# A change to a kernel

A Trainium2 kernel in raw Bass. Each change is traced through the code before it is run; then its result is given, and at the end why.

## The inputs

From the reference program:

~~~python
D_MODEL = 1024
BATCH = 1
SEQ = 512
DEPTH = 2
HEAD_DIM = 64
FOX_HEADS = 6
DIFF_HEADS = 4
DIFF_QK_DIM = 32
DIFF_V_DIM = 64
DSA_HEADS = 6
DSA_KV_DIM = 64
IDX_HEADS = 4
IDX_DIM = 64
DSA_TOPK = 256
ROPE_THETA = 500000.0
ROPE_FRACTION = 4
Q_BLOCK = 128
NORM_EPS = 1e-6
FFN_HIDDEN = -(-8 * D_MODEL // (3 * 256)) * 256
MIX_WIDTH = FOX_HEADS * HEAD_DIM + DIFF_HEADS * DIFF_V_DIM + DSA_HEADS * HEAD_DIM
SPLIT_SIZES = (
    FOX_HEADS * HEAD_DIM,
    FOX_HEADS * HEAD_DIM,
    FOX_HEADS * HEAD_DIM,
    FOX_HEADS,
    DIFF_HEADS * 2 * DIFF_QK_DIM,
    DIFF_HEADS * 2 * DIFF_QK_DIM,
    DIFF_HEADS * DIFF_V_DIM,
    DSA_HEADS * HEAD_DIM,
    DSA_KV_DIM,
    DSA_KV_DIM,
    IDX_HEADS * IDX_DIM,
    IDX_DIM,
    IDX_HEADS,
)
IN_WIDTH = sum(SPLIT_SIZES)
DEPTH_2 = 1
CHUNK = 64
LEFT_CHUNKS = 8
BAND = LEFT_CHUNKS + 1
ATTN_HEADS = 8
D_ATTN = ATTN_HEADS * HEAD_DIM
MAX_REL = 256
REL_FUTURE = CHUNK - 1
N_REL = REL_FUTURE + MAX_REL + 1
N_BRANCH = 2
def setup_inputs(seed=0):
    out = dict(first_inputs(seed))
    for name, value in second_inputs(seed + 1).items():
        if name != "x":
            out[name + "_2"] = value
    return out
def setup_inputs(seed=0):
    import zlib
    import numpy as np
    out = dict(_drawn_inputs(seed))
    spreads = {}
    factors = {'fox_qn': 5.565,
     'fox_kn': 5.888,
     'diff_qn': 3.655,
     'diff_kn': 3.068,
     'diff_subln': 3.412,
     'dsa_qn': 8.0,
     'dsa_kn': 5.714,
     'mix_norm_gain_2': 3.372,
     'b_gate_2': 5.967,
     'q_gain_2': 8.0,
     'k_gain_2': 8.0,
     'rel_bias_2': 3.531,
     'ssm_lambda_re_2': 64.0,
     'ssm_lambda_im_2': 3.157,
     'ssm_b_re_2': 3.153,
     'ssm_b_im_2': 3.804,
     'ssm_c_re_2': 3.437,
     'ssm_c_im_2': 3.564,
     'b_glu_2': 26.963,
     'group_bias_2': 35.522,
     'expert_bias_2': 36.451,
     'ffn_norm_gain_2': 5.537}
    for name, (base, spread) in spreads.items():
        noise = np.random.default_rng([zlib.crc32(name.encode()), seed]).standard_normal(out[name].shape)
        drawn = base * np.exp(spread * noise) if base else spread * noise
        out[name] = __import__('jax').numpy.asarray(drawn.astype(out[name].dtype))
    for name, factor in factors.items():
        out[name] = (out[name] * factor).astype(out[name].dtype)
    return out
~~~

## The kernel

This version passes the check below. Parts that the changes do not touch are left out, as marked.

~~~python
import math
from contextlib import ExitStack
import concourse.bass as bass
from concourse import mybir
F32 = mybir.dt.float32
F32R = mybir.dt.float32r
ALU = mybir.AluOpType
ACT = mybir.ActivationFunctionType
AX = mybir.AxisListType.X
P = 128
SEQ = 512
TB = SEQ // P
D = 1024
KD = D // P
DEPTH = 2
# ... lines 16 to 19 left out
HEAD = 64
# ... lines 21 to 30 left out
HB = HID // P
# ... lines 32 to 38 left out
GROUPS, GROUP, STATE = 32, 16, 64
ST = GROUPS * STATE // P
# ... lines 41 to 43 left out
EXPERTS = MOE_G * MOE_E
ROUTES = MOE_G + EXPERTS
CHOSEN = 2
SPILLS = (CHOSEN * SEQ - EXPERTS) // P
# ... lines 48 to 61 left out
PAR = {name: sum(n for _, n in PARAMS[:i]) for i, (name, _) in enumerate(PARAMS)}
PAR_COLS = sum(n for _, n in PARAMS)
class Core:
# ... lines 65 to 83 stand in the diff
        count[0] += 1
        ins.then_inc(sem, 1)
        engine.wait_ge(sem, count[0])
    return link
def inverse_root(nc, link, v, root, t):
    link(nc.vector.reciprocal(root, root))
    link(nc.vector.tensor_tensor(t, root, root, ALU.mult))
    link(nc.vector.tensor_tensor(t, t, v, ALU.mult))
    link(nc.vector.tensor_scalar(t, t, -0.5, 1.5, ALU.mult, ALU.add))
    link(nc.vector.tensor_tensor(root, root, t, ALU.mult))
def pairs(engine, n, step, peel_last=False):
# ... lines 95 to 97 left out
    if turns > 0:
        with engine.Fori(0, turns) as turn:
            step(2 * turn + 2, 0, False)
# ... lines 101 to 107 stand in the diff
        gain_row = None
        if rows is not None:
            xs, gain_row, gain_row_dram = rows
        else:
            xs = core.sb(f"{name}_normed", [P, TB, D], ctx=st) if norm else src
# ... lines 113 to 115 left out
        banks = [core.psum(f"{name}_ps{b}", [P, SEQ], st) for b in range(4)]
# ... lines 117 to 125 left out
        with nc.Block() as block:
            @block.sync
            def _(sp):
                if gain is not None:
                    sp.dma_start(gain[:], gain_dram).then_inc(gain_in, 16)
                if gain_row is not None:
                    sp.dma_start(gain_row[:], gain_row_dram).then_inc(gain_in, 16)
                if ahead:
                    ahead(sp)
            if norm:
                @block.gpsimd
                def _(pool):
                    nc.gpsimd.memset(half[:], -0.5).then_inc(rooted, 1)
                    for t in range(TB):
                        pool.wait_ge(squared_dve if t % 2 else squared, t // 2 + 1)
                        s_t = ss[:, t:t + 1]
                        nc.gpsimd.tensor_scalar(s_t, s_t, 1.0 / D, NORM_EPS, ALU.mult, ALU.add).then_inc(rooted, 1)
                        pool.wait_ge(rooted, 2 * t + 2)
                        nc.gpsimd.tensor_tensor(rstd[:, t:t + 1], s_t, half[:, t:t + 1], ALU.pow).then_inc(rooted, 1)
            @block.scalar
            def _(act):
                if norm:
                    for t in range(0, TB, 2):
                        nc.scalar.activation(scratch[t][:], src[:, t, :], ACT.Square,
                                             accum_out=ss[:, t:t + 1]).then_inc(squared, 1)
                if gain is not None:
                    act.wait_ge(gain_in, 16)
                for k in range(tiles):
                    act.wait_ge(turned, k + 1)
                    if gain is None:
                        nc.scalar.copy(hi[:, k, :], banks[k % 4][:]).then_inc(hi_done, 1)
# ... lines 157 to 164 stand in the diff
                    for t in range(1, TB, 2):
                        nc.vector.tensor_tensor_reduce(out=scratch[t][:], in0=src[:, t, :], in1=src[:, t, :], scale=1.0,
                                                       scalar=0.0, op0=ALU.mult, op1=ALU.add,
                                                       accum_out=ss[:, t:t + 1]).then_inc(squared_dve, 1)
                    for t in range(TB):
                        dve.wait_ge(rooted, 2 * t + 3)
                        if gain_row is not None:
                            if t == 0:
                                dve.wait_ge(gain_in, 16)
                            nc.vector.scalar_tensor_tensor(xs[:, t, :], src[:, t, :], rstd[:, t:t + 1], gain_row[:],
                                                           ALU.mult, ALU.mult).then_inc(scaled, 1)
                        else:
                            nc.vector.tensor_scalar(xs[:, t, :], src[:, t, :], rstd[:, t:t + 1], None,
                                                    ALU.mult).then_inc(scaled, 1)
                if gain is not None:
                    dve.wait_ge(gain_in, 16)
                for k in range(tiles):
                    dve.wait_ge(hi_done, k + 1)
                    hi_k = hi[:, k, :].bitcast(F32)
                    if gain is None:
                        nc.vector.tensor_tensor(lo[:, k, :], banks[k % 4][:], hi_k, ALU.subtract).then_inc(lo_done, 1)
# ... lines 186 to 193 stand in the diff
                    last = nc.tensor.transpose(banks[k % 4][:, t * P:(t + 1) * P], xs[:, t, k * P:(k + 1) * P], ident)
                    if t == TB - 1:
                        last.then_inc(turned, 1)
                early = 4 if norm else 0
                for t in range(TB if norm else 0):
                    pe.wait_ge(scaled, t + 1)
                    for k in range(early):
                        turn(k, t)
                for k in range(early, tiles):
                    if k >= 4:
                        pe.wait_ge(lo_done, k - 3)
                    for t in range(TB):
                        turn(k, t)
class FirstChunks:
    def __init__(self, core, name, chunk_dram, ctx):
        self.core, self.dram = core, chunk_dram
        self.loaded = [core.sem(f"{name}_chunk_in{c}", ctx) for c in range(2)]
        self.hi_done = core.sem(f"{name}_chunk_hi", ctx)
        self.lo_done = core.sem(f"{name}_chunk_lo", ctx)
    def load(self, sp, c):
        sp.dma_start(self.core.raw[c][:], self.dram(c)).then_inc(self.loaded[c], 16)
    def split_hi(self, act):
        act.wait_ge(self.loaded[0], 16)
        self.core.nc.scalar.copy(self.core.w_hi[0][:], self.core.raw[0][:]).then_inc(self.hi_done, 1)
    def split_lo(self, dve):
        dve.wait_ge(self.hi_done, 1)
        self.core.nc.vector.tensor_tensor(self.core.w_lo[0][:], self.core.raw[0][:], self.core.w_hi[0][:].bitcast(F32),
                                          ALU.subtract).then_inc(self.lo_done, 1)
class NextNorm:
    def __init__(self, core, name, slots, gain_row, banks, ctx):
        self.core, self.slots, self.gain_row, self.banks = core, slots, gain_row, banks
        self.gain_in, self.squared, self.rooted, self.scaled, self.turned, self.hi_done, self.lo_done = (
            core.sem(f"{name}_{n}", ctx) for n in ("gain_in", "squared", "rooted", "scaled", "turned", "hi_done", "lo_done"))
    def load_gain(self, sp, gain_dram):
        sp.dma_start(self.gain_row, gain_dram).then_inc(self.gain_in, 16)
# ... lines 229 to 232 left out
    def square(self, act, t):
        if t >= 2:
            act.wait_ge(self.turned, 2 * (t - 1))
        self.core.nc.scalar.activation(self.slots[t % 2], self.core.x[:, t, :], ACT.Square,
                                       accum_out=self.core.norm_ss[:, t:t + 1]).then_inc(self.squared, 1)
    def root(self, pool, t):
        s_t = self.core.norm_ss[:, t:t + 1]
        pool.wait_ge(self.squared, t + 1)
        self.core.nc.gpsimd.tensor_scalar(s_t, s_t, 1.0 / D, NORM_EPS, ALU.mult, ALU.add).then_inc(self.rooted, 1)
        pool.wait_ge(self.rooted, 2 * t + 1)
        self.core.nc.gpsimd.tensor_tensor(self.core.norm_rstd[:, t:t + 1], s_t, self.core.norm_half[:, t:t + 1],
                                          ALU.pow).then_inc(self.rooted, 1)
    def scale(self, dve, t):
        if t == 0:
            dve.wait_ge(self.gain_in, 16)
        dve.wait_ge(self.rooted, 2 * t + 2)
        self.core.nc.vector.scalar_tensor_tensor(self.slots[t % 2], self.core.x[:, t, :], self.core.norm_rstd[:, t:t + 1],
                                                 self.gain_row, ALU.mult, ALU.mult).then_inc(self.scaled, 1)
    def turn(self, pe, t):
        pe.wait_ge(self.scaled, t + 1)
        if t >= 2:
            pe.wait_ge(self.lo_done, 2 * (t - 1))
        for h in range(2):
            for k in range(4):
                col = (4 * h + k) * P
                last = self.core.nc.tensor.transpose(self.banks[2 * (t % 2) + h][:, k * P:(k + 1) * P],
                                                     self.slots[t % 2][:, col:col + P], self.core.const[:, C_ID:C_ID + P])
            last.then_inc(self.turned, 1)
    def hi(self, act, t):
        for h in range(2):
            bank, hi, _ = self.half(t, h)
            act.wait_ge(self.turned, 2 * t + h + 1)
            self.core.nc.scalar.copy(hi, bank).then_inc(self.hi_done, 1)
    def lo(self, dve, t):
        for h in range(2):
            bank, hi, lo = self.half(t, h)
            dve.wait_ge(self.hi_done, 2 * t + h + 1)
            self.core.nc.vector.tensor_tensor(lo, bank, hi.bitcast(F32), ALU.subtract).then_inc(self.lo_done, 1)
# ... lines 271 to 276 stand in the diff
        raw_gu = core.raw[1], core.raw[0]
        raw_d = core.sb(f"{name}_raw_d", [P, HB, D], ctx=st)
        gain_row = core.sb(f"{name}_gain_row", [P, D], ctx=st)
        d_hi = [core.sb(f"{name}_d_hi{s}", [P, HB, D], F32R, ctx=st) for s in range(2)]
        d_lo = [core.sb(f"{name}_d_lo{s}", [P, HB, D], F32R, ctx=st) for s in range(2)]
# ... lines 282 to 284 left out
        up_ps = [[core.psum(f"{name}_up{m}{b}", [P, SEQ], st) for b in range(HB)] for m in range(2)]
# ... lines 286 to 297 left out
        norm = NextNorm(core, f"{name}_norm", [raw_d[:, n, :] for n in range(2)], gain_row[:],
                        [up_ps[m][b] for b in range(HB) for m in range(2)], st)
        first = FirstChunks(core, f"{name}_next", next_chunk, st)
        with nc.Block() as block:
            @block.sync
            def _(sp):
# ... lines 304 to 314 left out
                norm.load_gain(sp, next_gain)
                pairs(sp, groups, step)
                sp.wait_ge(lo_done, 3 * (groups - 1) + 1)
                for c in range(2):
                    first.load(sp, c)
# ... lines 320 to 325 stand in the diff
                return ((raw_gu[0][:], gu_hi[s][0][:], gu_lo[s][0][:]), (raw_gu[1][:], gu_hi[s][1][:], gu_lo[s][1][:]),
                        (raw_d[:], d_hi[s][:], d_lo[s][:]))
# ... lines 328 to 471 left out
NORMED = (1, 2, 3, 4, 6, 7, 9, 10)
# ... lines 473 to 491 left out
    return (16, 17, 19)[p], 18, HEAD * m, HEAD * (m + 1)
def mixer(core, w, layer):
# ... lines 494 to 499 stand in the diff
    with ExitStack() as st:
# ... lines 501 to 504 left out
        o_flat = core.sb("mix_out", [P, TB * D], ctx=st)
# ... lines 506 to 509 left out
        root = [core.sb(f"mix_root{p}", [P, TB * 8], ctx=st) for p in range(len(NORMED))]
# ... lines 511 to 542 left out
        def sem(name):
            return core.sem(f"mix_{name}", st)
        par_in, w_loaded = sem("par_in"), [sem("w_in0"), sem("w_in1")]
        norm = NextNorm(core, "n2", [sqk[:].rearrange("p t d -> p (t d)")[:, n * D:(n + 1) * D] for n in range(2)],
                        fqk[:].rearrange("p t h d -> p (t h d)")[:, 0:D], [s_ps[0], s_ps[1], s_ps[2], t_ps[0]], st)
# ... lines 548 to 590 left out
        with nc.Block() as block:
            @block.sync
            def _(sp):
                sp.dma_start(par[:], w["params"][layer].partition_broadcast(P)).then_inc(par_in, 16)
                sp.dma_start(core.lam_init[:], w["lam"][layer].partition_broadcast(P)).then_inc(par_in, 16)
                sp.dma_start(core.gain_t[:], w["gain_t"][layer]).then_inc(par_in, 16)
                for c in range(2, MIX_CHUNKS):
                    if c >= 3:
                        sp.wait_ge(lo_done, split(c - 2, 1))
                    sp.dma_start(w_raw[c % 2][:], w["w_mix"][layer, c]).then_inc(w_loaded[c % 2], 16)
                sp.wait_ge(unit_turned, 2 * FOX)
                norm.load_gain(sp, w["ffn_norm"][layer].partition_broadcast(P))
                for c, part in ((MIX_CHUNKS, "w_gate"), (MIX_CHUNKS + 1, "w_up")):
                    sp.wait_ge(lo_done, split(c - 2, 1))
                    sp.dma_start(w_raw[c % 2][:], w[part][layer, 0]).then_inc(w_loaded[c % 2], 16)
                sp.wait_ge(w_loaded[(MIX_CHUNKS + 1) % 2], 16 * ((MIX_CHUNKS + 1) // 2))
            @block.gpsimd
            def _(pool):
                def split_lo(c, h):
                    s = c % 2
                    cols = slice(h * HALF, (h + 1) * HALF)
                    pool.wait_ge(hi_done, split(c, h))
                    nc.gpsimd.tensor_tensor(w_lo[s][:, cols], w_raw[s][:, cols], w_hi[s][:, cols].bitcast(F32),
                                            ALU.subtract).then_inc(lo_done, 1)
# ... lines 615 to 630 left out
                                            ALU.subtract).then_inc(unit_lo, 1)
                nc.gpsimd.memset(half[:], -0.5).then_inc(ones, 1)
# ... lines 633 to 641 stand in the diff
                        split_lo(p + 3, h)
                for u in range(4):
# ... lines 644 to 660 left out
            def _(act):
                def split_hi(c, h):
                    s = c % 2
                    cols = slice(h * HALF, (h + 1) * HALF)
                    if h == 0:
                        if c >= 2:
                            act.wait_ge(w_loaded[s], 16 * (c // 2))
                            act.wait_ge(*chunk_used(c - 2))
                    nc.scalar.copy(w_hi[s][:, cols], w_raw[s][:, cols]).then_inc(hi_done, 1)
                def heads_out(c, t, b, col, count):
                    src = b[:, col:col + count * HEAD].rearrange("p (h d) -> p h d", d=HEAD)
# ... lines 672 to 698 left out
                def square(p):
                    v, heads, d = group(p)
                    act.wait_ge(evicted, TB * (NORMED[p] + 1))
                    if p:
                        act.wait_ge(sq_summed, p)
                    sq = squares[:, 0:TB * heads * d].rearrange("p (t h d) -> p t h d", t=TB, d=d)
                    nc.scalar.activation(sq, v, ACT.Square).then_inc(squared, 1)
                def unit_out_of(u):
# ... lines 707 to 714 left out
                    nc.scalar.activation(unit_in[u % 2][0:r, :], bank("unit", u)[0:r, :], ACT.Copy,
                                         scale=core.gain_t[0:r, col:col + 1]).then_inc(unit_out, 1)
                def relu_of(i):
                    for h in range(IDX):
# ... lines 719 to 722 left out
                        nc.scalar.activation(relu[m % 2][:, 0:(i + 1) * P], s_ps[m % 3][:, 0:(i + 1) * P], ACT.Relu,
                                             scale=HEAD ** -0.5).then_inc(relued, 1)
                def exp(n):
# ... lines 726 to 731 left out
                    nc.scalar.activation(prob[i][:], s_ps[n % 3][:, 0:(i + 1) * P], ACT.Exp, bias=neg_max[:, i:i + 1],
                                         scale=-1.0, accum_out=row_sum[a % 2][:, i:i + 1]).then_inc(exped, 1)
# ... lines 734 to 740 left out
                for c in range(3):
# ... lines 742 to 750 left out
                    if c == 1:
# ... lines 752 to 754 left out
                        nc.scalar.activation(e[:], e[:], ACT.Exp, scale=-1.0).then_inc(logged, 1)
# ... lines 756 to 804 left out
            def _(dve):
# ... lines 806 to 820 left out
                def sum_squares(p):
# ... lines 822 to 824 left out
                    nc.vector.tensor_reduce(root[p][:, 0:TB * heads], sq, AX, ALU.add).then_inc(sq_summed, 1)
                def normalise(p):
# ... lines 827 to 830 left out
                    if NORMED[p] >= 6:
# ... lines 832 to 835 left out
                        for h0, count, name in parts:
                            turn = v[:, :, h0:h0 + count, 0:d // 4]
                            gain = par[:, PAR[name]:PAR[name] + d // 4].unsqueeze(1).unsqueeze(1)
# ... lines 839 to 923 left out
                for i in BLK:
                    diag = top[i][:, i * P:(i + 1) * P]
                    nc.vector.tensor_tensor(diag, diag, const[:, C_ROPE - P:C_ROPE], ALU.add).then_inc(masked, 1)
# ... lines 927 to 994 left out
            def _(pe):
# ... lines 996 to 1048 left out
                def score(n):
# ... lines 1050 to 1054 left out
                    rows, cols = slice(r0, r1), slice(i * P, (i + 1) * P)
# ... lines 1056 to 1058 left out
                    nc.tensor.matmul(s, u_hi[q][rows, cols], u_lo[k][rows, 0:width], start=False, stop=True).then_inc(scored, 1)
# ... lines 1060 to 1154 left out
                for t in range(1, TB):
                    norm.turn(pe, t)
def first_block(core, w, layer):
    with ExitStack() as lay:
        with ExitStack() as mix:
            core.par = core.sb("par", [P, PAR_COLS], ctx=mix)
            core.lam_init = core.sb("lam_init", [P, 2], ctx=mix)
            core.gain_t = core.sb("gain_t", [P, 6], ctx=mix)
# ... lines 1163 to 1169 stand in the diff
TWO_PI_HI = 6.28125
TWO_PI_LO = TWO_PI - TWO_PI_HI
ROUND = 1.5 * 2 ** 23
PI_EDGE = 3.1415925
CH = 8
# ... lines 1175 to 1182 left out
POWERS = CH + 1
# ... lines 1184 to 1191 left out
REL_AT = {32: 0, 33: 1, 34: 2, REL_LAST: 3}
def second_mixer(core, w):
# ... lines 1194 to 1199 stand in the diff
        u_t = core.sb("u2_t", [P, SQT, SEQ], ctx=st)
        squares = core.sb("squares2", [P, TB * W2_COLS], ctx=st)
        root = [core.sb(f"root2_{p}", [P, TB * 4], ctx=st) for p in range(4)]
# ... lines 1203 to 1270 left out
        def sem(name):
            return core.sem(f"two_{name}", st)
# ... lines 1273 to 1327 left out
        with nc.Block() as block:
            @block.sync
            def _(sp):
# ... lines 1331 to 1335 left out
                for n in range(2):
                    sp.dma_start(step[n * STATE:(n + 1) * STATE, :],
                                 w["log_step2"][n].partition_broadcast(STATE)).then_inc(rates_in, 16)
# ... lines 1339 to 1345 left out
                def zero_rows(first, last):
                    for b in range(first, min(last, BLOCKS)):
                        sp.dma_start(core.moe_in[b * P:(b + 1) * P, :], w["zero"].partition_broadcast(P)).then_inc(emptied, 16)
                load(2)
                sp.dma_start(par2[:], w["params2"].partition_broadcast(P)).then_inc(par_in, 16)
                sp.dma_start(feature2[:], w["feature2"]).then_inc(par_in, 16)
# ... lines 1352 to 1368 left out
                for i in range(CH):
                    rows = slice(i * GROUP, (i + 1) * GROUP)
                    sp.dma_start(within[rows], core.spread.rearrange("(g c) n -> c g n", c=GROUP)[:, :, i * GROUP:i * GROUP + P]).then_inc(within_in, 16)
# ... lines 1372 to 1393 left out
                for t in range(TB):
                    for c in range(2):
                        sp.dma_start(x_old[t][c], core.x_save[:, t * D + c * 512:t * D + (c + 1) * 512]).then_inc(x_back, 16)
# ... lines 1397 to 1399 left out
            def _(pool):
                def split_lo(c, h):
                    s = c % 2
                    cols = slice(h * HALF, (h + 1) * HALF)
                    pool.wait_ge(hi_done, split(c, h))
                    nc.gpsimd.tensor_tensor(w_lo[s][:, cols], w_raw[s][:, cols], w_hi[s][:, cols].bitcast(F32),
                                            ALU.subtract).then_inc(lo_done, 1)
                def norm_root(p):
                    pool.wait_ge(sq_summed, p + 1)
                    nc.gpsimd.tensor_scalar(root[p][:], root[p][:], 1.0 / HEAD, NORM_EPS, ALU.mult, ALU.add).then_inc(rooted, 1)
                    pool.wait_ge(rooted, 2 * p + 1)
                    nc.gpsimd.tensor_tensor(root[p][:], root[p][:], half[:], ALU.pow).then_inc(rooted, 1)
# ... lines 1412 to 1423 left out
                def mask_bias(j):
                    diag = bias[j % 2][:, SEQ - P:SEQ]
                    pool.wait_ge(bias_in[j % 2], 16 * (j // 2 + 1))
                    nc.gpsimd.tensor_tensor(diag, diag, const[:, C_CHUNK:C_CHUNK + P], ALU.add).then_inc(bias_done, 1)
# ... lines 1428 to 1434 stand in the diff
                norm_root(1)
                for h in range(2):
                    split_lo(6, h)
                norm_root(2)
                for h in range(2):
                    split_lo(7, h)
                for h in range(2):
                    split_lo(8, h)
# ... lines 1443 to 1473 left out
            def _(act):
                def split_hi(c, h):
                    s = c % 2
                    cols = slice(h * HALF, (h + 1) * HALF)
                    if h == 0:
                        if c >= 2:
                            act.wait_ge(w_loaded[s], 16 * (c // 2))
                            act.wait_ge(summed, sums[last_of(c - 2)])
                    nc.scalar.copy(w_hi[s][:, cols], w_raw[s][:, cols]).then_inc(hi_done, 1)
# ... lines 1483 to 1493 left out
                def evict_gate(f):
# ... lines 1495 to 1500 left out
                    nc.scalar.activation(gate(f), bank("gate", f)[:], ACT.Identity,
                                         bias=feature2[:, F_GATE + f:F_GATE + f + 1]).then_inc(gate_out, 1)
                def square(p):
                    act.wait_ge(qkv_out, TB * (p + 1))
                    if p:
                        act.wait_ge(sq_summed, p)
                    nc.scalar.activation(squares[:].rearrange("p (t d) -> p t d", t=TB), heads_of(p), ACT.Square).then_inc(squared, 1)
# ... lines 1508 to 1510 left out
                def evict_unit(u):
# ... lines 1512 to 1517 left out
                    nc.scalar.activation(unit_in[u % 2], bank("unit", u)[:], ACT.Copy,
                                         scale=gain_t[:, u % 2:u % 2 + 1]).then_inc(unit_out, 1)
                def exp(n):
# ... lines 1521 to 1526 left out
                    nc.scalar.activation(prob[i], s_ps[n % 3][:, 0:(i + 1) * P], ACT.Exp, bias=neg_max[:, i:i + 1],
                                         scale=-1.0, accum_out=row_sum[a % 2][:, i:i + 1]).then_inc(exped, 1)
# ... lines 1529 to 1536 left out
                nc.scalar.activation(mag_ch[:], mag[:], ACT.Exp, scale=1.0 * CH).then_inc(exped0, 1)
# ... lines 1538 to 1540 left out
                nc.scalar.activation(hs, ang, ACT.Sin, scale=0.5).then_inc(sined, 1)
# ... lines 1542 to 1550 left out
                for n in range(2):
                    rows = slice(n * STATE, (n + 1) * STATE)
                    nc.scalar.copy(b_diag[rows, :, :, n * GROUP:(n + 1) * GROUP].rearrange("p m i c -> p (m i) c"),
                                   bb[rows].rearrange("p m i c -> p (m i) c")).then_inc(b_out, 1)
# ... lines 1555 to 1604 left out
                for n in range(REL_LAST + 1):
# ... lines 1606 to 1621 left out
                    if n in REL_GLU:
                        f = REL_GLU[n]
                        act.wait_ge(summed, sums["glu", f])
                        nc.scalar.activation(glu_in[:, f, :], bank("glu", f)[:], ACT.Identity,
                                             bias=feature2[:, F_GLU + f:F_GLU + f + 1]).then_inc(glu_out, 1)
# ... lines 1627 to 1661 left out
            def _(dve):
# ... lines 1663 to 1678 left out
                def sum_squares(p):
                    dve.wait_ge(squared, p + 1)
                    nc.vector.tensor_reduce(root[p][:], squares[:].rearrange("p (m d) -> p m d", d=HEAD), AX, ALU.add).then_inc(sq_summed, 1)
# ... lines 1682 to 1742 left out
                shape = [P, ST, GROUP]
# ... lines 1744 to 1757 left out
                while n < POWERS:
                    m = min(n, POWERS - n)
                    shape = [P, ST, m]
# ... lines 1761 to 1773 left out
                def spread_over(mats, a, b, n):
                    shape = [P, ST, n, GROUP]
# ... lines 1776 to 1779 left out
                shape, b_re, b_im, pr, pi, other = spread_over(in_m, bb[:, 0], bb[:, 1], CH)
# ... lines 1781 to 1788 left out
                shape, c_re, c_no, pr, pi, other = spread_over(out_m, c_t[:, 0], c_t[:, 1], POWERS)
# ... lines 1790 to 1804 left out
                while n < NC:
                    shape = [P, ST, n]
# ... lines 1807 to 1902 left out
            def _(pe):
# ... lines 1904 to 1958 left out
                def inputs():
                    pe.wait_ge(in_out, 2 * SQT)
                    pe.wait_ge(u_in, 16 * CH)
                    for i in range(ST):
                        for m in range(2):
                            for n in range(2):
                                rows = slice(n * STATE, (n + 1) * STATE)
# ... lines 1966 to 1977 left out
                def outputs(h):
                    if h == 0:
                        pe.wait_ge(turned_back, 2)
                    for i in range(8 * h, 8 * h + 8):
                        for m in range(2):
                            for n in range(2):
                                rows = slice(n * STATE, (n + 1) * STATE)
# ... lines 1985 to 1993 left out
                def score(n):
                    a, i = divmod(n, TB)
                    qs, ks = a // 2 * 2 % 4, (a // 2 * 2 + 1) % 4
                    width, cols, rows = (i + 1) * P, slice(i * P, (i + 1) * P), slice(HEAD * (a % 2), HEAD * (a % 2 + 1))
# ... lines 1998 to 2002 left out
                    nc.tensor.matmul(s, u_hi[qs][rows, cols], u_lo[ks][rows, 0:width], start=False, stop=True).then_inc(scored, 1)
# ... lines 2004 to 2081 left out
class ExpertWeights:
# ... lines 2083 to 2088 left out
    def load_gu(self, sp, e, s, h):
        k0, k1 = h * KD // 2, (h + 1) * KD // 2
        src = self.w["w_e_gu2"][e].rearrange("p (k n) -> p k n", k=KD)[:, k0:k1, :]
        sp.dma_start(self.gu[s][:, k0:k1, :], src).then_inc(self.gu_in[s][h], 16)
    def load_down(self, sp, e, s):
        src = self.w["w_e_down2"][e].rearrange("p (k n) -> p k n", k=HB)
        sp.dma_start(self.down[s][:], src).then_inc(self.down_in[s], 16)
    def ahead(self, sp):
        for s in range(2):
            for h in range(2):
                self.load_gu(sp, s, s, h)
# ... lines 2100 to 2105 stand in the diff
        wlo = core.sb("route_lo", [P, KD, ROUTES], F32R, ctx=st)
        logit_t = core.sb("route_logit_t", [ROUTES, SEQ], ctx=st)
# ... lines 2108 to 2132 left out
        const = core.const
        g_exp, one_g, pos, e_sel, prob, one_1, one_2, left = (four[:, n] for n in range(8))
        g_max, g_prob, best, e_max, e_sum, p1, p2 = (one[:, n] for n in range(7))
        with nc.Block() as block:
# ... lines 2137 to 2142 stand in the diff
                n = 0
                for k in range(KD):
                    for aw, ww in ((hi, whi), (lo, whi), (hi, wlo)):
# ... lines 2146 to 2163 left out
            def _(act):
                act.wait_ge(w_in, 16)
                nc.scalar.copy(whi[:], raw[:]).then_inc(hi_done, 1)
                act.wait_ge(summed, 1)
                nc.scalar.copy(logit_t[:], t_ps[:]).then_inc(copied, 1)
                act.wait_ge(shifted, 1)
                nc.scalar.activation(g_exp, g_exp, ACT.Exp).then_inc(exped, 1)
                act.wait_ge(shifted, 2)
                nc.scalar.activation(prob, prob, ACT.Exp).then_inc(exped, 1)
            @block.vector
            def _(dve):
# ... lines 2175 to 2228 left out
                shape = [P, TB, EXPERTS]
                link(nc.vector.scalar_tensor_tensor(spilled, upto_here, P + 0.5, bcast(spill.unsqueeze(1), shape), ALU.is_gt, ALU.mult))
                tt(own, upto_here, bcast(const[:, C_OWN:C_OWN + EXPERTS].unsqueeze(1), shape), ALU.add)
# ... lines 2232 to 2235 left out
                link(nc.vector.tensor_copy(slot[:], slot_f[:]))
                shape = [1, SPILLS, EXPERTS]
                tt(spill_f[:], bcast(upto[0:1].unsqueeze(1), shape), bcast(const[0:1, C_COUNT:C_COUNT + SPILLS].unsqueeze(2), shape), ALU.is_le)
                link(nc.vector.tensor_reduce(spill_n[:], spill_f[:], AX, ALU.add))
# ... lines 2240 to 2245 stand in the diff
        gu_lo = [core.sb(f"moe_gu_lo{s}", [P, KD, 2 * HID], F32R, ctx=st) for s in range(2)]
        d_hi = [core.sb(f"moe_d_hi{s}", [P, HB, D], F32R, ctx=st) for s in range(2)]
        d_lo = [core.sb(f"moe_d_lo{s}", [P, HB, D], F32R, ctx=st) for s in range(2)]
# ... lines 2249 to 2261 left out
        x_in = [core.sem(f"moe_x_in{s}", st) for s in range(2)]
# ... lines 2263 to 2279 left out
        ident = core.const[:, C_ID:C_ID + P]
        gu_in, d_in = w_moe.gu_in, w_moe.down_in
        with nc.Block() as block:
            @block.gpsimd
            def _(pool):
                for t in range(TB):
                    for n in range(CHOSEN):
# ... lines 2287 to 2292 stand in the diff
                for b in range(2, BLOCKS):
                    s = b % 2
                    e = b if b < EXPERTS else spills[b - EXPERTS]
                    for h in range(2):
                        sp.wait_ge(gu_lo_done, 2 * (b - 2) + h + 1)
                        w_moe.load_gu(sp, e, s, h)
                    sp.wait_ge(d_lo_done, b - 1)
                    w_moe.load_down(sp, e, s)
                for s in range(2):
                    sp.wait_ge(y_out[s], 16 * len(range(s, BLOCKS, 2)))
            @block.scalar
            def _(act):
                def load_x(b):
                    s = b % 2
                    act.dma_start(xb[s], core.moe_in[b * P:(b + 1) * P, :]).then_inc(x_in[s], 16)
# ... lines 2308 to 2329 left out
                def h_hi(b):
# ... lines 2331 to 2380 left out
            def _(dve):
# ... lines 2382 to 2395 left out
                def h_lo(b):
# ... lines 2397 to 2411 left out
                def y_half(b):
# ... lines 2413 to 2417 left out
                    nc.vector.tensor_copy(y[s][:, HD:D], down_ps[1][:]).then_inc(y_dve, 1)
# ... lines 2419 to 2437 left out
            def _(pe):
                def x_turn(b):
                    s = b % 2
                    pe.wait_ge(x_in[s], 16 * (b // 2 + 1))
# ... lines 2442 to 2490 left out
                h_turn(BLOCKS - 1)
                down(BLOCKS - 1)
# ... lines 2493 to 2498 stand in the diff
        added = core.sem("moe_added", st)
        stored = core.sem("stored", st)
        out_t = out.rearrange("a (t p) d -> p (a t) d", p=P)
        with nc.Block() as block:
            @block.gpsimd
            def _(pool):
                for t in range(TB):
                    for n in range(CHOSEN):
# ... lines 2507 to 2512 stand in the diff
                    for n in range(CHOSEN):
                        dve.wait_ge(fetched[n][t], 16)
                        if n:
                            dve.wait_ge(added, CHOSEN * t + n)
                        nc.vector.scalar_tensor_tensor(x[:, t, :], got[n][t][:], share[:, n, t:t + 1], x[:, t, :],
                                                       ALU.mult, ALU.add).then_inc(added, 1)
            @block.sync
            def _(sp):
                for t in range(TB):
                    sp.wait_ge(added, CHOSEN * (t + 1))
                    sp.dma_start(out_t[:, t, :], x[:, t, :]).then_inc(stored, 16)
                sp.wait_ge(stored, 16 * TB)
def second_block(core, w, out, pers):
# ... lines 2526 to 2536 stand in the diff
            slot = core.sb("moe_slot", [P, CHOSEN, TB], mybir.dt.int32, ctx=b)
            spill_of = core.sb("moe_spill_of", [1, SPILLS], mybir.dt.int32, ctx=b)
            w_moe = ExpertWeights(core, w, b)
            with ExitStack() as r:
                hi = core.sb("e_hi", [P, KD, SEQ], F32R, ctx=r)
                lo = core.sb("e_lo", [P, KD, SEQ], F32R, ctx=r)
                gain_row = core.sb("moe_gain_row", [P, D], ctx=r)
                transpose_split(core, "m2", x, hi, lo, KD, norm=True, ahead=w_moe.ahead,
                                rows=(rows, gain_row, w["ffn_gain2"].partition_broadcast(P)))
# ... lines 2546 to 2559 stand in the diff
        core.u_save = nc.dram_tensor("u_save", [SSM, SEQ], F32, kind="Internal").ap()
        core.y_save = nc.dram_tensor("y_save", [SSM, SEQ], F32, kind="Internal").ap()
        core.spread = nc.dram_tensor("spread", [SSM, SPREAD], F32, kind="Internal").ap()
        core.moe_out = nc.dram_tensor("moe_out", [SLOTS, D], F32, kind="Internal").ap()
        pers = ctx.enter_context(ExitStack())
# ... lines 2565 to 2592 stand in the diff
    r = np.arange(P)
    c = np.zeros((P, C_COLS), f)
# ... lines 2595 to 2612 left out
def kernel(**inputs):
# ... lines 2614 to 2623 left out
    def rows(m, groups):
# ... lines 2625 to 2627 left out
    def per_feature(g):
        return g.reshape(*g.shape[:-1], -1, P).swapaxes(-1, -2)
# ... lines 2630 to 2634 left out
    for at in cols:
        part = np.concatenate([a["w_in"][:, :, n:n + m] for n, m in zip(at[::2], at[1::2])], 2)
        w_in.append(chunks(np.pad(part, ((0, 0), (0, 0), (0, MIX_WIDTH - part.shape[2]))), 1, MIX_WIDTH))
    w_in = np.concatenate(w_in, 1)
    gain_t = np.ones((DEPTH, P, 6), np.float32)
    for n, name in enumerate(("fox_qn", "fox_kn", "diff_qn", "diff_kn", "dsa_qn", "dsa_kn")):
        g = a[name].copy()
        if n >= 2:
            g[:, :g.shape[1] // 4] = 1
        gain_t[:, :HEAD if n < 2 else P, n] = np.tile(g, (1, 1 if n < 2 else P // g.shape[1]))
# ... lines 2645 to 2651 stand in the diff
    }
    b = {k[:-2]: v[0] for k, v in a.items() if k.endswith("_2")}
    rel = np.clip(np.arange(P)[:, None] - np.arange(SEQ)[None, :] + SEQ - P, -REL_FUTURE, MAX_REL) + REL_FUTURE
    def by_state(m):
        m = m.reshape(ST, P, *m.shape[2:])
# ... lines 2657 to 2659 left out
    q0, k0, v0, u0, g0, end = 0, ATTN2, 2 * ATTN2, 3 * ATTN2, 3 * ATTN2 + SSM, 3 * ATTN2 + SSM + 2 * D
# ... lines 2661 to 2688 left out
~~~

## The check

Each version is built for the chip and then run in the instruction-level simulator with its race detector on. The run must end, and the outputs must be finite and agree with the reference within bounds. A version can fail by a data race, a semaphore race, a deadlock, NaN or inf, wrong values, a read of memory that it has not written, or a refusal by the build. The simulator fills memory that was never written with NaN and refuses most reads of bytes that still belong to an earlier tile.

## Change 1, to the kernel above

~~~diff
--- before.py
+++ after.py
@@ -65,19 +65,22 @@
     def __init__(self, nc, ctx):
         self.nc, self.ctx = nc, ctx
     def sb(self, name, shape, dt=F32, ctx=None):
-        return (ctx or self.ctx).enter_context(self.nc.sbuf_tensor(name, shape, dt))
+        return (ctx or self.ctx).enter_context(self.nc.sbuf_tensor(name + self.tag, shape, dt))
     def psum(self, name, shape, ctx):
-        return ctx.enter_context(self.nc.psum_tensor(name, shape, F32))
+        return ctx.enter_context(self.nc.psum_tensor(name + self.tag, shape, F32))
     def sem(self, name, ctx):
-        s = ctx.enter_context(self.nc.semaphore(name))
+        s = ctx.enter_context(self.nc.semaphore(name + self.tag))
         self.to_clear.append(s)
         return s
+    def used_sems(self):
+        old, self.to_clear = self.to_clear, []
+        return old
     def clear(self):
-        for s in self.to_clear:
+        for s in self.used_sems():
             self.nc.gpsimd.sem_clear(s)
-        self.to_clear = []
         self.nc.all_engine_barrier()
     to_clear = []
+    tag = ""
 def chained(engine, sem):
     count = [0]
     def link(ins):
@@ -101,7 +104,7 @@
             step(2 * turn + 3, 1, False)
     for i in range(2 + 2 * max(turns, 0), n):
         step(i, i % 2, False)
-def transpose_split(core, name, src, hi, lo, tiles, gain=None, gain_dram=None, norm=False, ahead=None, rows=None, first=None):
+def transpose_split(core, name, src, hi, lo, tiles, gain=None, gain_dram=None, norm=False, ahead=None, rows=None):
     nc = core.nc
     with ExitStack() as st:
         scratch = [core.sb(f"{name}_squares{t}", [P, D], ctx=st) for t in range(TB)] if norm else None
@@ -157,8 +160,6 @@
                     else:
                         nc.scalar.activation(hi[:, k, :], banks[k % 4][:], ACT.Copy,
                                              scale=gain[:, k:k + 1]).then_inc(hi_done, 1)
-                if first:
-                    first.split_hi(act)
             @block.vector
             def _(dve):
                 if norm:
@@ -186,8 +187,6 @@
                     else:
                         nc.vector.scalar_tensor_tensor(lo[:, k, :], banks[k % 4][:], gain[:, k:k + 1], hi_k,
                                                        ALU.mult, ALU.subtract).then_inc(lo_done, 1)
-                if first:
-                    first.split_lo(dve)
             @block.tensor
             def _(pe):
                 def turn(k, t):
@@ -271,6 +270,7 @@
 def feed_forward(core, name, groups, w_gate, w_up, w_down, next_chunk, next_gain):
     nc = core.nc
     x, hi, lo = core.x, core.h_hi, core.h_lo
+    old = core.used_sems()
     with ExitStack() as st:
         gu_hi, gu_lo = ([[part[1], part[0]], [core.sb(f"{name}_gu_{p}{m}", [P, KD * HID], F32R, ctx=st) for m in range(2)]]
                         for p, part in (("hi", core.w_hi), ("lo", core.w_lo)))
@@ -320,6 +320,8 @@
                 sp.wait_ge(first.loaded[1], 16)
             @block.gpsimd
             def _(pool):
+                for s in old:
+                    nc.gpsimd.sem_clear(s)
                 for t in range(TB):
                     norm.root(pool, t)
             def parts(s):
@@ -494,6 +496,7 @@
     nc = core.nc
     par, const, x = core.par, core.const, core.x
     h_hi, h_lo, w_hi, w_lo, w_raw = core.h_hi, core.h_lo, core.w_hi, core.w_lo, core.raw
+    old = core.used_sems()
     HK = KD // 2
     HALF = MIX_WIDTH * KD // 2
     BLK = range(1, TB)
@@ -633,9 +636,12 @@
                 nc.gpsimd.memset(fqk[:, :, 0:FOX, HEAD + 1:HEAD + 2], 1.0).then_inc(ones, 1)
                 nc.gpsimd.memset(fqk[:, :, FOX:2 * FOX, HEAD:HEAD + 1], 1.0).then_inc(ones, 1)
                 pool.wait_ge(ones, 1)
-                for c in range(1, 3):
-                    for h in range(2):
-                        split_lo(c, h)
+                for h in range(2):
+                    split_lo(1, h)
+                for s in old:
+                    nc.gpsimd.sem_clear(s)
+                for h in range(2):
+                    split_lo(2, h)
                 for p in range(3):
                     norm_root(p)
                     for h in range(2):
@@ -1163,7 +1169,6 @@
             mixer(core, w, layer)
         feed_forward(core, "ffn", FFN_GROUPS, lambda g: w["w_gate"][layer, g], lambda g: w["w_up"][layer, g],
                      lambda g: w["w_down"][layer, g], lambda c: w["w_next"][layer, c], w["gain_next"][layer].partition_broadcast(P))
-        core.clear()
 G_BIAS, PAR2_COLS = 0, ROUTES
 F_GATE, F_GLU, F_D, FEATURE_COLS = 0, 2 * D // P, 2 * D // P + SQT, 2 * D // P + 2 * SQT
 TWO_PI = 2 * math.pi
@@ -1194,6 +1199,7 @@
     nc = core.nc
     const, par2, feature2 = core.const, core.par2, core.feature2
     h_hi, h_lo, w_hi, w_lo, w_raw = core.h_hi, core.h_lo, core.w_hi, core.w_lo, core.raw
+    old = core.used_sems()
     HALF = W2_COLS * KD // 2
     with ExitStack() as st:
         q_v = [core.sb(f"{n}2", [P, TB, ATTN2], ctx=st) for n in "qv"]
@@ -1428,7 +1434,11 @@
                 nc.gpsimd.memset(half[:], -0.5).then_inc(ready, 1)
                 nc.gpsimd.memset(b_diag, 0.0).then_inc(diag_set, 1)
                 pool.wait_ge(ready, 1)
-                for c in range(1, 6):
+                for h in range(2):
+                    split_lo(1, h)
+                for s in old:
+                    nc.gpsimd.sem_clear(s)
+                for c in range(2, 6):
                     for h in range(2):
                         split_lo(c, h)
                 norm_root(0)
@@ -2100,6 +2110,7 @@
             self.load_down(sp, s, s)
 def route(core, w, hi, lo, share, slot, spill_of):
     nc = core.nc
+    old = core.used_sems()
     with ExitStack() as st:
         raw = core.sb("route_raw", [P, KD, ROUTES], ctx=st)
         whi = core.sb("route_hi", [P, KD, ROUTES], F32R, ctx=st)
@@ -2137,6 +2148,10 @@
             @block.sync
             def _(sp):
                 sp.dma_start(raw[:].rearrange("p k n -> p (k n)"), w["w_route2"]).then_inc(w_in, 16)
+            @block.gpsimd
+            def _(pool):
+                for s in old:
+                    nc.gpsimd.sem_clear(s)
             @block.tensor
             def _(pe):
                 pe.wait_ge(lo_done, 1)
@@ -2240,6 +2255,7 @@
                 link(nc.vector.tensor_scalar(spill_of[:], spill_n[:], EXPERTS - 1.0, None, ALU.min))
 def experts(core, w_moe, rows, slot, spill_of):
     nc = core.nc
+    old = core.used_sems()
     HK, HD = KD // 2, D // 2
     with ExitStack() as st:
         gu_hi = [core.sb(f"moe_gu_hi{s}", [P, KD, 2 * HID], F32R, ctx=st) for s in range(2)]
@@ -2287,6 +2303,8 @@
                         nc.gpsimd.indirect_dma_start(
                             out=core.moe_in[:, :], out_offset=bass.IndirectOffsetOnAxis(ap=slot[:, n, t:t + 1], axis=0),
                             in_=rows[:, t, :], in_offset=None).then_inc(scattered, 16)
+                for s in old:
+                    nc.gpsimd.sem_clear(s)
             @block.sync
             def _(sp):
                 spills = [sp.value_load(spill_of[0:1, j:j + 1], min_val=0, max_val=EXPERTS - 1) for j in range(SPILLS)]
@@ -2493,6 +2511,7 @@
 def combine(core, share, slot, out):
     nc = core.nc
     x = core.x
+    old = core.used_sems()
     with ExitStack() as st:
         got = [[core.sb(f"moe_got{n}{t}", [P, D], ctx=st) for t in range(TB)] for n in range(CHOSEN)]
         fetched = [[core.sem(f"moe_fetched{n}{t}", st) for t in range(TB)] for n in range(CHOSEN)]
@@ -2507,6 +2526,8 @@
                         nc.gpsimd.indirect_dma_start(
                             out=got[n][t][:], out_offset=None, in_=core.moe_out[:, :],
                             in_offset=bass.IndirectOffsetOnAxis(ap=slot[:, n, t:t + 1], axis=0)).then_inc(fetched[n][t], 16)
+                for s in old:
+                    nc.gpsimd.sem_clear(s)
             @block.vector
             def _(dve):
                 for t in range(TB):
@@ -2526,11 +2547,8 @@
     nc = core.nc
     x = core.x
     with ExitStack() as blk:
-        core.par2 = core.par2_tile
-        core.feature2 = core.feature2_tile
         second_mixer(core, w)
         pers.close()
-        core.clear()
         with ExitStack() as b:
             rows = core.sb("moe_rows", [P, TB, D], ctx=b)
             share = core.sb("moe_share", [P, CHOSEN, TB], ctx=b)
@@ -2546,14 +2564,13 @@
                 route(core, w, hi, lo, share, slot, spill_of)
             experts(core, w_moe, rows, slot, spill_of)
             combine(core, share, slot, out)
-        core.clear()
 def build(nc, w, out):
     with ExitStack() as ctx:
         core = Core(nc, ctx)
         core.x = core.sb("x", [P, TB, D])
         core.const = core.sb("const", [P, C_COLS])
-        core.par2_tile = core.sb("par2", [P, PAR2_COLS])
-        core.feature2_tile = core.sb("feature2", [P, FEATURE_COLS])
+        core.par2 = core.sb("par2", [P, PAR2_COLS])
+        core.feature2 = core.sb("feature2", [P, FEATURE_COLS])
         core.norm_ss, core.norm_rstd, core.norm_half = (core.sb(f"norm_{n}", [P, TB]) for n in ("ss", "rstd", "half"))
         core.moe_in = nc.dram_tensor("moe_in", [SLOTS, D], F32, kind="Internal").ap()
         core.x_save = nc.dram_tensor("x_save", [P, TB * D], F32, kind="Internal").ap()
@@ -2565,28 +2582,64 @@
         core.h_hi, core.h_lo = (core.sb(f"h_{n}", [P, KD, SEQ], F32R, ctx=pers) for n in ("hi", "lo"))
         core.w_hi, core.w_lo = ([core.sb(f"w_{n}{s}", [P, KD * MIX_WIDTH], F32R, ctx=pers) for s in range(2)] for n in ("hi", "lo"))
         core.raw = [core.sb(f"w_raw{s}", [P, KD * MIX_WIDTH], ctx=pers) for s in range(2)]
-        with ExitStack() as st:
-            x_in = core.sem("x_in", st)
-            gain = core.sb("norm_gain", [P, KD], ctx=st)
-            first = FirstChunks(core, "start", lambda c: w["w_mix"][0, c], st)
-            def ahead(sp):
+        load_and_norm(core, w)
+        for layer in range(DEPTH):
+            core.tag = f"_{layer}"
+            first_block(core, w, layer)
+        core.tag = ""
+        second_block(core, w, out, pers)
+        core.clear()
+def load_and_norm(core, w):
+    nc = core.nc
+    with ExitStack() as st:
+        const_in = core.sem("const_in", st)
+        x_in = [core.sem(f"x_in{t}", st) for t in range(TB)]
+        half_set = core.sem("half_set", st)
+        slots = [core.sb(f"n1_slot{n}", [P, D], ctx=st) for n in range(2)]
+        gain_row = core.sb("n1_gain_row", [P, D], ctx=st)
+        norm = NextNorm(core, "n1", [s[:] for s in slots], gain_row[:], [core.psum(f"n1_ps{b}", [P, SEQ], st) for b in range(4)], st)
+        first = FirstChunks(core, "start", lambda c: w["w_mix"][0, c], st)
+        x_dram = w["x"].rearrange("a (t p) d -> p (a t) d", p=P)
+        with nc.Block() as block:
+            @block.sync
+            def _(sp):
+                for t in range(TB):
+                    sp.dma_start(core.x[:, t, :], x_dram[:, t, :]).then_inc(x_in[t], 16)
+                    if t == 0:
+                        norm.load_gain(sp, w["attn_norm"].partition_broadcast(P))
+                        sp.dma_start(core.const[:], w["const"]).then_inc(const_in, 16)
                 for c in range(2):
                     first.load(sp, c)
                 sp.wait_ge(first.loaded[1], 16)
-            with nc.Block() as block:
-                @block.sync
-                def _(sp):
-                    sp.dma_start(core.x[:], w["x"].rearrange("a (t p) d -> p (a t) d", p=P)).then_inc(x_in, 16)
-                    sp.dma_start(core.const[:], w["const"]).then_inc(x_in, 16)
-                    sp.wait_ge(x_in, 32)
-                @block.gpsimd
-                def _(pool):
-                    nc.gpsimd.memset(core.norm_half[:], -0.5)
-            transpose_split(core, "n1", core.x, core.h_hi, core.h_lo, KD, gain, w["attn_norm"], norm=True, ahead=ahead, first=first)
-            core.clear()
-        with nc.Fori(0, DEPTH) as layer:
-            first_block(core, w, layer)
-        second_block(core, w, out, pers)
+            @block.gpsimd
+            def _(pool):
+                nc.gpsimd.memset(core.norm_half[:], -0.5).then_inc(half_set, 1)
+                pool.wait_ge(half_set, 1)
+                for t in range(TB):
+                    norm.root(pool, t)
+            @block.scalar
+            def _(act):
+                for t in range(TB):
+                    act.wait_ge(x_in[t], 16)
+                    norm.square(act, t)
+                    if t >= 1:
+                        norm.hi(act, t - 1)
+                norm.hi(act, TB - 1)
+                first.split_hi(act)
+            @block.vector
+            def _(dve):
+                for t in range(TB):
+                    dve.wait_ge(x_in[t], 16)
+                    norm.scale(dve, t)
+                    if t >= 1:
+                        norm.lo(dve, t - 1)
+                norm.lo(dve, TB - 1)
+                first.split_lo(dve)
+            @block.tensor
+            def _(pe):
+                pe.wait_ge(const_in, 16)
+                for t in range(TB):
+                    norm.turn(pe, t)
 def constants():
     import numpy as np
     f = np.float32
@@ -2645,7 +2698,7 @@
     w = {
         "x": a["x"], "const": constants(), "lam": lam,
         "params": np.concatenate([a[n] for n, _ in PARAMS], 1),
-        "attn_norm": per_feature(a["attn_norm"][0]), "ffn_norm": a["ffn_norm"],
+        "attn_norm": a["attn_norm"][0], "ffn_norm": a["ffn_norm"],
         "w_mix": np.concatenate([w_in, rows(a["w_out"], MIX_OUT)], 1), "gain_t": gain_t,
         "w_gate": chunks(gu[:, :, :FFN], FFN_GROUPS, HID), "w_up": chunks(gu[:, :, FFN:], FFN_GROUPS, HID),
         "w_down": rows(a["w_down"], FFN_GROUPS),
~~~

### Trace

**Step 1. The hunks.**
- a. `Core`: names get `self.tag`; `used_sems()` hands over and empties `to_clear`; `clear()` uses it.
- b. `transpose_split` loses `first` and the two `first.split_*` calls.
- c. `feed_forward`, `mixer`, `second_mixer`, `route`, `experts`, `combine`: `old = core.used_sems()` at entry, `sem_clear` of `old` on the pool queue inside the block.
- d. `core.clear()` (clear plus `all_engine_barrier`) leaves `first_block`, both places in `second_block` and the start; one is added at the end of `build`.
- e. `par2`, `feature2` are named directly.
- f. `nc.Fori(0, DEPTH)` becomes a Python loop with tags `_0`, `_1`.
- g. New `load_and_norm`: `x_in[0..3]`, `const_in`, `half_set`, two slots, `gain_row`, four PSUM banks, `NextNorm`, `FirstChunks`.
- h. Host: `attn_norm` is a flat row of D values.

**Step 2. What a block boundary orders.** The Trainium skill does not say. In the passing code the first block loads `core.x` with only `sp.wait_ge(x_in, 32)`, and ACT squares `src` in the next block with no wait. `mixer` to `feed_forward` and `route` to `experts` to `combine` had no `clear()` between them either, and `experts` reads `slot` on pool with no wait. The race detector accepted those reads, so a block exit orders all engines. The data side of hunk d is covered by that exit.

**Step 3. Semaphore numbers and `old`.** `old` holds semaphores of earlier phases, most of whose `ExitStack`s have closed. Does the new phase receive the same hardware numbers? The semaphore allocator is not printed, and the Trainium skill does not say. The passing code gives a bound. `mixer`'s semaphores were freed at its exit and cleared only after `feed_forward`. Had `feed_forward` received those numbers, it would have begun with nonzero values, and waits such as `wait_ge(self.loaded[0], 16)` would have been met early. The same holds for `route`, `experts` and `combine`. So a freed number is not handed out again at once. A clear in phase n+1 hits only numbers of phase n.

**Step 4. Clear against the old waits.** Every wait and engine increment on `old` lies in an earlier block, so step 2 orders them before the clear. For SP's DMA increments the check is that the full count is awaited first:
- `load_and_norm`: `x_in[t]` is awaited at 16 by ACT and DVE, `const_in` by PE, `gain_in` by DVE at t=0, `loaded[0]` by `split_hi`, `loaded[1]` by SP.
- `mixer`: the last load c = MIX_CHUNKS+1 is awaited by SP. The load c = MIX_CHUNKS on the other slot has no SP wait; `act.wait_ge(w_loaded[s], 16 * (c // 2))` covers it if `split_hi` runs for it, and that call is in lines left out. `feed_forward` takes `raw_gu` from `raw[1], raw[0]`, and its group-0 handling is left out too.
- `feed_forward`: `first.loaded[1]` is awaited by SP before exit.
- `second_mixer`: `emptied` and `x_back` waits are left out. `pers.close(); core.clear()` followed this block directly before, so the clear comes no earlier now.

**Step 5. A live semaphore inside `old`.** The sequence in `second_block` decides this. `second_mixer`'s semaphores are no longer cleared after it. `ExpertWeights(core, w, b)` is then built with context `b`; it owns `gu_in[s][h]` and `down_in[s]`. Its constructor is left out, but it takes `core` and a context like `FirstChunks`, and every printed semaphore comes from `core.sem`, which runs `self.to_clear.append(s)`. `transpose_split("m2")` does not call `used_sems`. So `old` in `route` contains the second mixer's semaphores, the m2 semaphores and the six `w_moe` semaphores.

`ahead(sp)` in the m2 block issues `load_gu(sp, s, s, h)` four times and `load_down` twice, each `.then_inc(..., 16)`. No wait on these semaphores is printed in `transpose_split`; the SP function ends after `ahead(sp)`. They are consumed in `experts`: `gu_in, d_in = w_moe.gu_in, w_moe.down_in`. Between the two, `route`'s pool function is only `for s in old: nc.gpsimd.sem_clear(s)`, with no wait.

Two courses follow. If the six DMAs are still counted as in flight, the clear is unordered with their increments: a semaphore race at `route`. If the block exit drains them, or they have landed, `gu_in[0][0]` goes 16 to 0 before `experts`. Block b=0 then needs `gu_in[0][0]` at its first value, while the next increment comes from `load_gu` for b=2 behind `sp.wait_ge(gu_lo_done, 1)`, which needs block 0's split. That is a cycle. The waits on `gu_in` are left out; their use is inferred from the names bound in `experts`. In the passing code these semaphores were cleared only after `combine`.

**Step 6. `load_and_norm` by hand.** ACT order: square0, square1, hi0, square2, hi1, square3, hi2, hi3, `split_hi`.
- t=0: `squared`=1; pool root gives `rooted` 1, 2; DVE `scale` waits 2, writes slot 0; PE `turned` 1, 2 into banks 0, 1.
- t=2: square waits `turned` ≥ 2, so PE has read slot 0. Turn waits `lo_done` ≥ 2 for banks 0, 1; DVE issues lo0 after scale1, lo1 after scale2, and no cycle forms.
- t=3: square waits `turned` ≥ 4, turn waits `lo_done` ≥ 4 (lo1), banks 2, 3.
- ACT `hi` and DVE `lo` on one bank are ordered by `hi_done` ≥ 2t+h+1.
- `norm_half` is written by the memset and fenced by `pool.wait_ge(half_set, 1)`; `const` by `const_in`; `gain_row` by `gain_in`.
This function is sound.

**Step 7. Remaining hunks.** Slots and `gain_row` add 12 KiB, against the 32 KiB of scratch and `xs` that n1 no longer allocates. `mixer` still starts at `split_lo(1, h)`; chunk 0 is split by `first`, and `raw[1]` is awaited. `attn_norm` of shape [D] broadcast over P fits `gain_row` [P, D]. Unrolling doubles the semaphores of `first_block`. If numbers were never reused, the 256 on the core, of which some are reserved, could be exceeded and the build refuse; the total cannot be formed from the printed lines, and the tags suggest names are the constraint handled. In `experts` and `combine`, `old` holds only the previous phase's semaphores.

**Step 8. Weighing.** The start, the FFN and mixer clears close on steps 2 to 4. The strongest fault is step 5: `route` clears the expert-weight semaphores between their increments and their waits. With no wait on the six DMAs before the clear, the detector should meet the unordered clear in `route` before the hang in `experts`. It is avoided only if the constructor bypasses `core.sem`. The forecast is a semaphore race, with deadlock second.

Verdict before the run: it fails with a semaphore race (chance of passing: 17 in 100).

### Result

The version failed with a semaphore race.

~~~text
SemaphoreRace: Pool (I-16561) clears semaphore 249:moe_gu_in00 from 16 to 0 but is not ordered after these increments of it, which may then land after it:
  SP (I-16341) (incremented it to 16)
~~~

## Trying a fix

Step 5 found it: Pool's clear I-16561 is `route`'s `sem_clear(s)`, SP's I-16341 is the `ahead` load behind `moe_gu_in00` at 16. A repair can keep the `w_moe` semaphores out of `old` in `route` and in `experts`; `second_block` can withhold them from both.

~~~diff
--- before.py
+++ after.py
@@ -2555,5 +2555,8 @@
             slot = core.sb("moe_slot", [P, CHOSEN, TB], mybir.dt.int32, ctx=b)
             spill_of = core.sb("moe_spill_of", [1, SPILLS], mybir.dt.int32, ctx=b)
+            old = core.used_sems()
             w_moe = ExpertWeights(core, w, b)
+            kept = core.used_sems()
+            core.to_clear = old
             with ExitStack() as r:
                 hi = core.sb("e_hi", [P, KD, SEQ], F32R, ctx=r)
@@ -2565,4 +2568,5 @@
             experts(core, w_moe, rows, slot, spill_of)
             combine(core, share, slot, out)
+            core.to_clear += kept
 def build(nc, w, out):
     with ExitStack() as ctx:
~~~

`route` now clears only the second mixer's and m2's semaphores, and `experts` only those of `route`. The expert-weight counts survive until the `core.clear()` at the end of `build`, which follows `combine` as in the passing kernel. The remaining risks are hidden behind the first stop: an increment in `experts` that its left-out lines do not await before `combine` clears it, or reuse of a number not yet cleared. Both look unlikely. Chance of passing: 85 in 100.

The patched version passed the check.

The pass confirms that withholding the `w_moe` semaphores from `route` and `experts` removes the reported race, and that neither risk in the forecast showed; the patched version was not run on a chip. The patch cures the fault. It gives up only the early clear of those semaphores, left to the `core.clear()` at the end of `build`. Whether they must also be kept from `experts` was not tested: no run kept them from `route` only. The printed code shows no other place to mend.

## Why change 1 failed

The rule is that a clear must be ordered after every earlier increment of the semaphore, and after every wait that still needs the count. The Trainium skill, page "DMA: Bandwidth & Descriptors", states that a DMA is known to be complete only through the full count of its semaphore. Before the change, these semaphores were cleared only after `combine`.

A chip would likely be harmed too: wiped increments leave `experts` short of its count on `gu_in`, a hang (not run; those waits are left out).

The trace in hindsight. Step 5 decided it. Two general sentences are false for `route`, as step 5 itself showed. Step 4 said that every wait on `old` lies in an earlier block, but the m2 block does not await `gu_in`, and `experts`, which binds it, comes later. Step 3 said that a clear in phase n+1 hits only numbers of phase n, but `route`'s list also held the second mixer's semaphores. The result settles that the left-out constructor does register its semaphores for clearing, that the build did not run out of semaphores (step 7), and that a block exit does not order an unawaited increment of a DMA issued by SP, which step 5 left open. Steps 2 and 3 inferred barrier and allocator behaviour from the passing code; steps 4 and 5 rested partly on left-out waits. The deadlock ranked second was not reached in the run; it would have the same cause, and the patched version does not deadlock.

To carry over. When semaphore clears move from a barrier into the next phase, list what the clear list holds at each collection point, and look for semaphores with an increment that nothing has yet awaited, or with a wait that comes in a later phase, as with prefetch DMAs.
